# A change to a kernel

A Trainium2 kernel in Tile. Each change is traced through the code before it is run; then its result is given, and at the end why.

## The inputs

From the reference program:

~~~python
D_MODEL = 1024
BATCH = 1
SEQ = 1024
DEPTH = 1
N_META = 16
BLOCK = 128
PAD = BLOCK - N_META
WINDOW = 128
A_HEADS = 8
A_KV_HEADS = 2
A_HEAD_DIM = 64
B_HEADS = 8
B_HEAD_DIM = 64
B_Q_RANK = 256
B_KV_RANK = 128
IDX_HEADS = 4
IDX_DIM = 64
TOPK_MAX = 256
N_BUCKETS = 32
MAX_DISTANCE = 128
TOTAL_HEADS = A_HEADS + B_HEADS
D_FF = -(-8 * D_MODEL // (3 * 256)) * 256
EPS = 1e-6
NEG = -1e30
IN_WIDTHS = (A_HEADS * A_HEAD_DIM, A_KV_HEADS * A_HEAD_DIM, A_KV_HEADS * A_HEAD_DIM,
             B_Q_RANK, B_KV_RANK, IDX_HEADS * IDX_DIM, IDX_DIM, IDX_HEADS, 2 * D_MODEL)
IN_SPLITS = tuple(sum(IN_WIDTHS[:i + 1]) for i in range(len(IN_WIDTHS) - 1))
D_IN = sum(IN_WIDTHS)
kernel_name = "hybrid_gated_swa_sink_dsa_mla_block"
_drawn_inputs = setup_inputs
def setup_inputs(seed: int = 0) -> dict:
    key = jax.random.key(seed)
    ks = jax.random.split(key, 24)
    f32 = jnp.float32
    def dense(k, shape, fan_in):
        return jax.random.normal(k, shape, f32) * (fan_in ** -0.5)
    def gain(k, shape):
        return 1.0 + 0.05 * jax.random.normal(k, shape, f32)
    return {
        "x": jax.random.normal(ks[0], (BATCH, SEQ, D_MODEL), f32),
        "meta_tokens": jax.random.normal(ks[1], (N_META, D_MODEL), f32),
        "attn_norm_g": gain(ks[2], (DEPTH, D_MODEL)),
        "w_in": dense(ks[3], (DEPTH, D_MODEL, D_IN), D_MODEL),
        "b_gates": 0.02 * jax.random.normal(ks[4], (DEPTH, 2 * D_MODEL), f32),
        "q_norm_g": gain(ks[5], (DEPTH, B_Q_RANK)),
        "kv_norm_g": gain(ks[6], (DEPTH, B_KV_RANK)),
        "w_uq": dense(ks[7], (DEPTH, B_Q_RANK, B_HEADS * B_HEAD_DIM), B_Q_RANK),
        "w_uk": dense(ks[8], (DEPTH, B_KV_RANK, B_HEADS, B_HEAD_DIM), B_KV_RANK),
        "w_uv": dense(ks[9], (DEPTH, B_KV_RANK, B_HEADS, B_HEAD_DIM), B_KV_RANK),
        "idx_k_ln_g": gain(ks[10], (DEPTH, IDX_DIM)),
        "idx_k_ln_b": 0.02 * jax.random.normal(ks[11], (DEPTH, IDX_DIM), f32),
        "sinks": 0.5 * jax.random.normal(ks[12], (DEPTH, A_HEADS), f32),
        "rel_bias": 0.2 * jax.random.normal(ks[13], (N_BUCKETS, TOTAL_HEADS), f32),
        "w_branch_a": dense(ks[14], (DEPTH, A_HEADS * A_HEAD_DIM, D_MODEL), A_HEADS * A_HEAD_DIM),
        "w_branch_b": dense(ks[15], (DEPTH, B_HEADS * B_HEAD_DIM, D_MODEL), B_HEADS * B_HEAD_DIM),
        "w_out": dense(ks[16], (DEPTH, D_MODEL, D_MODEL), D_MODEL),
        "ffn_norm_g": gain(ks[17], (DEPTH, D_MODEL)),
        "w_ffn_gate": dense(ks[18], (DEPTH, D_MODEL, D_FF), D_MODEL),
        "w_ffn_up": dense(ks[19], (DEPTH, D_MODEL, D_FF), D_MODEL),
        "w_ffn_down": dense(ks[20], (DEPTH, D_FF, D_MODEL), D_FF),
        "final_norm_g": gain(ks[21], (D_MODEL,)),
    }
def setup_inputs(seed=0):
    import zlib
    import numpy as np
    out = dict(_drawn_inputs(seed))
    spreads = {}
    factors = {'attn_norm_g': 3.31,
     'b_gates': 8.0,
     'q_norm_g': 8.0,
     'kv_norm_g': 7.14,
     'idx_k_ln_g': 5.895,
     'idx_k_ln_b': 8.0,
     'sinks': 64.0,
     'rel_bias': 2.898,
     'ffn_norm_g': 6.502}
    for name, (base, spread) in spreads.items():
        noise = np.random.default_rng([zlib.crc32(name.encode()), seed]).standard_normal(out[name].shape)
        drawn = base * np.exp(spread * noise) if base else spread * noise
        out[name] = jnp.asarray(drawn.astype(out[name].dtype))
    for name, factor in factors.items():
        out[name] = (out[name] * factor).astype(out[name].dtype)
    return out
~~~

## The kernel

This version passes the check below. Parts that the changes do not touch are left out, as marked.

~~~python
from contextlib import ExitStack, nullcontext
import numpy as np
import concourse.bass as bass
from concourse import mybir
from concourse.masks import make_identity
F32 = mybir.dt.float32
F32R = mybir.dt.float32r
BF = mybir.dt.bfloat16
I32 = mybir.dt.int32
U16 = mybir.dt.uint16
I16 = mybir.dt.int16
AF = mybir.ActivationFunctionType
# ... lines 13 to 16 left out
P = 128
D = 1024
KC = D // P
T = 1024
NB = T // P
NM = 16
C = NM + T
# ... lines 24 to 28 left out
EPS = 1e-6
NBUCK = 32
NT = 383
UNIT = 1024
WOUT_AT = {1: ("11",), 3: ("12",), 5: ("22",), 7: ("21",)}
HALF1 = (4, 5, 6, 7, 0, 1, 2, 3)
WINOGRAD = {"m1": ("11", "11", None, ((0, 0, ALU.add),)), "m2": ("12", "21", None, ((0, 0, ALU.add),)),
            "m3": ("s4", "22", "m5", ((0, 1, ALU.add),)), "m4": ("22", "t4", None, ((1, 0, ALU.subtract),)),
            "m5": ("s1", "t1", None, ((1, 1, ALU.add),)), "m6": ("s2", "t2", "m1", ((0, 1, ALU.add),)),
            "m7": ("s3", "t3", "m6", ((1, 0, ALU.add), (1, 1, ALU.add)))}
# ... lines 39 to 55 left out
ACT_ROWS = ((7, 2), (5, 3))
ONP = (("p", 2), ("dp", 1), ("dp", 1), ("dp", 1), ("p", 2), ("p", 2), ("p", 2), ("p", 2))
WA = dict(tag="wa", unit=512, bufs=6)
# ... lines 59 to 61 left out
def width(j):
    return NM + P * (j + 1)
# ... lines 64 to 71 left out
    res, at = [], 0
# ... lines 73 to 76 left out
def block_kernel(tc, nc, I, out):
    es = ExitStack()
    with es:
        dr = es.enter_context(tc.tile_pool(name="dr", bufs=1, space=DRAM))
        const = es.enter_context(tc.tile_pool(name="const", bufs=1))
        Program(tc, nc, I, out, dr, const).run()
class Program:
    def __init__(self, tc, nc, I, out, dr, const):
        self.tc, self.nc, self.I, self.out, self.dr, self.const = tc, nc, I, out, dr, const
# ... lines 86 to 89 left out
        self.ps_es.close()
        for name, n in (("mm", mm), ("sp", sp), ("tp", tp), ("pv", pv), ("gp", gp)):
            if n:
                pool = self.ps_es.enter_context(self.tc.tile_pool(name=name, bufs=n, space=PSUM, reuse_waits="tile"))
                setattr(self, name, pool)
    def pool(self, name, bufs=1, side=None):
        return self.tc.tile_pool(name=name, bufs=bufs, side=side, reuse_waits="tile")
# ... lines 97 to 111 stand in the diff
        lv = lo.rearrange("p (m e) q -> p m e q", e=2)
        for e in range(2):
            own, other = slice(64 * e, 64 * e + 64), slice(64 - 64 * e, 128 - 64 * e)
            nc.scalar.activation(hv[own, :, e, :], ps[own], AF.Copy, scale=scale)
            nc.vector.scalar_tensor_tensor(lv[:64, :, e, :], ps[own], scale, hv[own, :, e, :].bitcast(F32),
                                           op0=ALU.mult, op1=ALU.subtract)
            nc.gpsimd.tensor_scalar(hv[other, :, e, :], hv[own, :, e, :].bitcast(F32), 1.0, 1.0, op0=ALU.mult, op1=ALU.mult)
# ... lines 119 to 123 left out
    def stack(self, ps, own, dst):
        nc = self.nc
        if own.start == 0:
            nc.scalar.copy(dst[:64], ps[own])
            nc.vector.tensor_sub(dst[64:], ps[own], dst[:64].bitcast(F32))
        else:
            nc.scalar.copy(dst[64:], ps[own])
            nc.gpsimd.tensor_scalar(dst[:64], dst[64:].bitcast(F32), 1.0, 1.0, op0=ALU.mult, op1=ALU.mult)
            nc.vector.tensor_sub(dst[64:], ps[own], dst[64:].bitcast(F32))
    def weights(self, pool, src, tag="w", unit=UNIT, raw_bufs=2, bufs=None, lo_dve=False, size=None, raw_pool=None):
        nc = self.nc
        tags = tag if isinstance(tag, tuple) else [f"{tag}_{nm}" for nm in ("hi", "lo", "raw")]
        srcs = src if isinstance(src, list) else [src]
        p, kc = srcs[0].shape[:2]
        n = sum(a.shape[2] for a in srcs)
        per = min(kc, max(1, unit // n))
        out = []
        for k0 in range(0, kc, per):
            kn = min(per, kc - k0)
            t = []
            for nm, dt, bf in zip(tags, (F32R, F32R, F32), (bufs, bufs, raw_bufs)):
                tl = (raw_pool if raw_pool and dt == F32 else pool).tile([p, size or unit], dt, name=nm, tag=nm, bufs=bf)
                t.append(tl[:, :kn * n].rearrange("p (k n) -> p k n", k=kn))
            at = 0
            for a in srcs:
                nc.sync.dma_start(t[2][:, :, at:at + a.shape[2]], a[:, k0:k0 + kn, :])
                at += a.shape[2]
            nc.scalar.copy(t[0], t[2])
            (nc.vector if lo_dve else nc.gpsimd).tensor_sub(t[1], t[2], t[0].bitcast(F32))
            out += [(t[0][:, k, :], t[1][:, k, :]) for k in range(kn)]
        return out
    def matmul(self, *args, **kw):
        mm = self.nc.tensor.matmul(*args, **kw)
        self.tensor_insts.append(mm.ins)
        return mm
    def transpose(self, *args):
        mm = self.nc.tensor.transpose(*args)
        self.tensor_insts.append(mm.ins)
        return mm
    def mm3(self, ps, terms, after=None, start=True, stop=True, **kw):
        n = len(terms)
        for i, (lh, ll, rh, rl) in enumerate(terms):
            for k, (a, b) in enumerate(((lh, rh), (lh, rl), (ll, rh))):
                first = next(after) if after else None
                with self.tc.issue_after(first) if first else nullcontext():
                    mm = self.matmul(ps, a, b, start=start and i + k == 0, stop=stop and i == n - 1 and k == 2, **kw)
        return mm.ins
    def rsqrt(self, pool, v, n, tag):
        nc = self.nc
        y = pool.tile([P, n], F32, name=f"{tag}_y", tag=f"{tag}_y", bufs=1)
        a = pool.tile([P, n], F32, name=f"{tag}_a", tag=f"{tag}_a", bufs=1)
        nc.gpsimd.tensor_tensor(y, v, self.power[:, :n], op=ALU.pow)
        nc.vector.tensor_mul(a, y, y)
        nc.vector.scalar_tensor_tensor(a, a, -0.5, v, op0=ALU.mult, op1=ALU.mult)
        nc.vector.scalar_tensor_tensor(y, a, 1.5, y, op0=ALU.add, op1=ALU.mult)
        return y
# ... lines 180 to 184 left out
    def setup(self, tmp):
        nc, I, const = self.nc, self.I, self.const
# ... lines 187 to 198 left out
        at = 0
# ... lines 200 to 209 left out
        pt = self.tp.tile([P, 512], F32, name="tp", tag="tp")
        nc.tensor.transpose(pt[:, :rows], raw, self.ident[:rows, :rows])
        nc.vector.tensor_copy(self.vec, pt[:, :rows])
# ... lines 213 to 218 left out
    def setup_late(self):
        nc = self.nc
        nc.vector.tensor_scalar(self.nsink, self.sink, -1.0, None, op0=ALU.mult)
        pt = self.tp.tile([P, 512], F32, name="tp", tag="tp")
        nc.tensor.transpose(pt[:, :2], self.ln, self.ident[:2, :2])
        nc.vector.tensor_copy(self.lnT, pt[:, :2])
    def bias_tables(self, tmp):
        nc, I = self.nc, self.I
# ... lines 227 to 242 left out
    def load_bias(self, dst, k, h=0):
        src = self.bias_dram[k][:, :, :]
        skew = bass.AP(tensor=src.tensor, offset=src.offset + 127 + NT * h, ap=[[8 * NT - 1, P], [NT, dst.shape[1]], [1, 256]])
        self.nc.sync.dma_start(dst, skew)
    def phase1(self):
        nc, I = self.nc, self.I
        self.wq_dram, self.bq_dram = [[[self.dr.tile([P, 512], F32, name=f"{nm}_dram{m}{h}") for h in range(2)] for m in range(4)]
# ... lines 250 to 264 left out
        self.wg = self.xh_es.enter_context(self.pool("wg", side="right"))
# ... lines 266 to 269 left out
        self.xt = [xtp.tile([P, KC, NM + 512], F32R, name=f"xt{i}") for i in range(2)]
# ... lines 271 to 274 left out
        at = [0, 0, 2 * sum(width(j) for j in (5, 4, 2, 1)), 0]
# ... lines 276 to 280 left out
        with self.pool("x") as xp, self.pool("setup") as tmp:
            self.load_x(xp)
            self.setup(tmp)
            self.norm_x(xp)
# ... lines 285 to 287 left out
        self.qnp = wa.enter_context(self.pool("qn"))
        self.wq0 = self.latent_weights()
        with self.pool("idx") as ip:
            self.indexer(ip)
        self.wp = wa.enter_context(self.pool("wa"))
        self.spread_bias()
        n1 = len(self.tensor_insts)
        search = self.select_topk(tk)
# ... lines 296 to 304 stand in the diff
        self.swa_es = ExitStack()
        self.window_setup(self.swa_es.enter_context(self.pool("swa")))
        for g in range(2):
            for b in range(NB):
                self.window_block(g, b, (self.pv, "pv"))
        self.swa_es.close()
        self.gates(0, n1, n2, len(self.tensor_insts))
        self.xt_es.close()
    def load_x(self, xp):
        nc, I = self.nc, self.I
        self.xtiles = {}
        for b in (0, 1, 2, 3, NB, 4, 5, 6, 7):
            n = NM if b == NB else P
            t = self.xtiles[b] = xp.tile([n, D], F32, name=f"x{b}")
# ... lines 319 to 323 left out
    def load_index_weights(self):
        nc, src = self.nc, self.win(1152, 324)
        for k in range(KC):
            raw = self.wg.tile([P, 512], F32, name="wa_raw", tag="wa_raw", bufs=2)[:, :324]
            nc.sync.dma_start(raw, src[:, k])
            hi, lo = self.wi[k]
            nc.scalar.copy(hi, raw)
            nc.gpsimd.tensor_sub(lo, raw, hi.bitcast(F32))
    def gate_weights(self, c):
        return self.weights(self.wg, self.win(1476 + P * c, P), raw_pool=self.wg, unit=512, bufs=WB)
    def norm_x(self, xp):
# ... lines 335 to 347 stand in the diff
                if i % 2 == 0:
                    nc.scalar.activation(junk[0][:n, :], tiles[b], AF.Square, accum_out=ss[:n, i:i + 1])
                else:
# ... lines 351 to 357 stand in the diff
                    nc.scalar.activation(tiles[b], tiles[b], AF.Copy, scale=r[:n, i:i + 1])
                else:
                    nc.vector.tensor_scalar(tiles[b], tiles[b], r[:n, i:i + 1], None, op0=ALU.mult)
            for k in range(KC):
                pool, tag = rings[k % len(rings)]
                pt = pool.tile([P, 512], F32, name=tag, tag=tag)
                for i in range(4):
                    nc.tensor.transpose(pt[:, P * i:P * i + P], tiles[4 * half + i][:, P * k:P * k + P], self.ident)
# ... lines 366 to 371 stand in the diff
                mv = xp.tile([P, KC, NM], F32, name="mv")
                nc.vector.tensor_mul(mv, pt[:, :P].rearrange("p (k t) -> p k t", k=KC),
                                     self.vec[:, gcol:gcol + KC].unsqueeze(2).to_broadcast([P, KC, NM]))
                self.split(mv, *[t[:, :, :NM] for t in self.xt])
    def tok(self, b):
        return slice(0, NM) if b == NB else slice(NM + P * b, NM + P * b + P)
    def x_parts(self, k, c):
        first = NM + 512
# ... lines 380 to 385 left out
    def win(self, lo, n):
        return self.I["w_in"][0][:, lo:lo + n].rearrange("(k p) n -> p k n", p=P)
    def indexer(self, ip):
        nc, I = self.nc, self.I
# ... lines 390 to 396 left out
        for b in [NB] + list(range(NB)):
            n = NM if b == NB else P
            ps = self.mm.tile([P, 512], F32, name="ps", tag="ps")
            lo = 68 if b == NB else 0
            self.mm3(ps[:n, lo:324], self.x_terms(b, w, slice(lo, 324)))
# ... lines 402 to 408 left out
            nc.scalar.copy(dup, ps[:, :256].rearrange("p (h d) -> p h d", h=4).unsqueeze(2).to_broadcast([P, 4, 2, 64]))
            pt = self.tp.tile([P, 512], F32, name="tp", tag="tp")
            for h in range(4):
                self.transpose(pt[:, P * h:P * h + P], dup[:, h].rearrange("p o d -> p (o d)"), self.ident)
            iqts[b] = [wk.tile([P, 4, P], F32R, name=f"{nm}{b}") for nm in ("iqh", "iql")]
            self.split(pt.rearrange("p (h q) -> p h q", h=4), *iqts[b])
        NBP = NB + 1
        mu = ip.tile([P, NBP], F32, name="mu")
        nc.vector.tensor_reduce(mu, ik, axis=AX.X, op=ALU.add)
# ... lines 418 to 422 left out
        nc.vector.tensor_reduce(var, sq, axis=AX.X, op=ALU.add)
        nc.vector.tensor_scalar(var, var, 1.0 / 64, EPS, op0=ALU.mult, op1=ALU.add)
        r = self.rsqrt(ip, var, NBP, "rk")
# ... lines 426 to 430 left out
        for bs in ([NB], [0, 1, 2, 3], [4, 5, 6, 7]):
            pt = self.tp.tile([P, 512], F32, name="tp", tag="tp")
            n = NM if bs[0] == NB else P
            for i, b in enumerate(bs):
                self.transpose(pt[:, n * i:n * i + n], ikd[:n, b].rearrange("p o d -> p (o d)"), self.ident[:n, :n])
            c = slice(self.tok(bs[0]).start, self.tok(bs[-1]).stop)
            nc.vector.tensor_scalar(val[:, c], pt[:, :n * len(bs)], self.lnT[:, 0:1], self.lnT[:, 1:2], op0=ALU.mult, op1=ALU.add)
            nc.scalar.copy(ikT[:, c], val[:, c])
# ... lines 439 to 442 left out
        for j in range(1, NB):
            W = width(j)
            iqt = iqts[j]
            for h in range(4):
# ... lines 447 to 456 left out
                if h == 0:
                    nc.vector.tensor_scalar(s, r[:, :W], wcol, 0.0, op0=ALU.mult, op1=ALU.add)
                else:
                    nc.vector.scalar_tensor_tensor(s, r[:, :W], wcol, s, op0=ALU.mult, op1=ALU.add)
# ... lines 461 to 471 left out
    def latent_weights(self):
        nc, src = self.nc, self.win(768, 256)
        parts = [self.qnp.tile([P, 2, T], F32R, name=f"wq{k}", tag=f"qn{k}", bufs=1).rearrange("p a (k n) -> p (a k) n", n=256)
                 for k in range(2)]
        for k in range(0, KC, 2):
            raw = self.wg.tile([P, 512], F32, name="wa_raw", tag="wa_raw", bufs=2).rearrange("p (k n) -> p k n", k=2)
            nc.sync.dma_start(raw, src[:, k:k + 2, :])
            hi, lo = [t[:, k:k + 2] for t in parts]
            nc.scalar.copy(hi, raw)
            nc.gpsimd.tensor_sub(lo, raw, hi.bitcast(F32))
        return [(parts[0][:, k], parts[1][:, k]) for k in range(KC)]
    def proj_tokens(self, lp):
        nc = self.nc
        NBP = NB + 1
        self.lraw = lp.tile([P, NBP, 384], F32, name="lraw")
        junk = lp.tile([P, 256], F32, name="junk")
        ss = lp.tile([P, 2 * NBP], F32, name="ssq")
        nc.vector.memset(ss, 1.0)
        for part in range(2):
            n0 = 256 if part == 0 else 128
            cols = [self.win(640, 128), self.win(1024, 128)]
            w = self.weights(self.wp, raw_pool=self.wg, src=cols, **WA) if part else self.wq0
            for b in list(range(NB)) + ([NB] if part else []):
                n = NM if b == NB else P
                ps = self.bank()
                self.mm3(ps[:n, :256], self.x_terms(b, w, slice(0, 256)))
                src = ps[:n, 256 - n0:256]
                nc.scalar.activation(junk[:n, :n0], src, AF.Square, accum_out=ss[:n, NBP * part + b:NBP * part + b + 1])
                nc.scalar.copy(self.lraw[:n, b, 256 * part:256 * part + n0], src)
                if part:
                    vraw = lp.tile([P, P], F32, name="vraw", tag="vraw", bufs=3)
                    nc.scalar.copy(vraw[:n], ps[:n, :P])
                    nc.sync.dma_start(self.wv_dram[:n, b], vraw[:n])
            half = ss[:, NBP * part:NBP * part + NBP]
            nc.vector.tensor_scalar(half, half, 1.0 / n0, EPS, op0=ALU.mult, op1=ALU.add)
        rlat = self.rsqrt(lp, ss, 2 * NBP, "rlat")
        for b in [NB] + list(range(NB)):
            n = NM if b == NB else P
            for part, cc in list(enumerate((slice(0, 256), slice(256, 384))))[b // NB:]:
                r = rlat[:n, part * NBP + b:part * NBP + b + 1]
                self.scaled = nc.vector.tensor_scalar(self.lraw[:n, b, cc], self.lraw[:n, b, cc], r, None, op0=ALU.mult).ins
    def latents(self, lp):
        nc, raw = self.nc, self.lraw
        self.ck = [lp.tile([P, C], F32R, name=f"ck{k}") for k in range(2)]
        self.qn = [self.qnp.tile([P, 2, T], F32R, name=f"qn{k}", tag=f"qn{k}", bufs=1) for k in range(2)]
        scales = [self.vec[:, self.col["q_norm_g"] + c:][:, :1] for c in range(2)] + [self.vec[:, self.col["kv_norm_g"]:][:, :1]]
        for bs in ([NB], [0, 1, 2, 3], [4, 5, 6, 7]):
            n = NM if bs[0] == NB else P
            c0 = 2 if n == NM else 0
            for c in range(c0, 3):
                pt = self.tp.tile([P, 512], F32, name="tp", tag="tp")
                for i, b in enumerate(bs):
# ... lines 524 to 530 stand in the diff
        return pool.tile([P, 512], F32, name=tag, tag=tag)
    def stored(self, lp, ps, dst, scale=None):
        n, m = ps.shape
        t = lp.tile([P, 512], F32, name="st", tag="st", bufs=4)[:n, :m]
        if scale is None:
            self.nc.scalar.copy(t, ps)
        else:
            self.nc.scalar.activation(t, ps, AF.Copy, scale=scale)
        self.nc.sync.dma_start(dst, t)
    def sparse_inputs(self, lp):
        I, ck, qn = self.I, self.ck, self.qn
        kw = dict(raw_pool=self.wg, **WA)
        wuq = self.weights(self.wp, I["w_uq"][0].rearrange("(k p) n -> p k n", p=P), **kw)
        wuk = self.weights(self.wp, I["w_uk"].rearrange("o c h d -> c o (h d)"), **kw)
        wuv = self.weights(self.wp, I["w_uv"].rearrange("o c h d -> c o (h d)"), **kw)
        for m in range(4):
            wc = slice(P * m, P * m + P)
            for h in range(2):
                ps = self.bank()
                c = slice(512 * h, 512 * h + 512)
                self.mm3(ps, [(wuq[k][0][:, wc], wuq[k][1][:, wc], qn[0][:, k, c], qn[1][:, k, c]) for k in range(2)])
                self.stored(lp, ps, self.bq_dram[m][h])
            at = 0
            for n in SPL:
                ps = self.bank()
                self.mm3(ps[:, :n], [(wuk[0][0][:, wc], wuk[0][1][:, wc], ck[0][:, at:at + n], ck[1][:, at:at + n])])
                self.stored(lp, ps[:, :n], self.bk_dram[m][:, at:at + n])
                at += n
        for b in range(NB + 1):
            n, c = NM if b == NB else P, self.tok(b)
            ps = self.bank()
            self.mm3(ps[:n], [(ck[0][:, c], ck[1][:, c], *wuv[0])])
            self.stored(lp, ps[:n], self.bv_dram[:n, b])
    def feature_cols(self, ps, w, wcols, lo, n, after=None):
# ... lines 565 to 570 stand in the diff
            ps = self.bank()
# ... lines 572 to 584 stand in the diff
    def window_setup(self, ap):
        nc = self.nc
        NBP = NB + 1
        self.ap = ap
        self.bt_a = ap.tile([P, 8, 256], F32, name="bt_a")
        self.load_bias(self.bt_a, 0)
        self.window_masks()
# ... lines 592 to 596 left out
        for n, bs in ((NM, slice(NB, NBP)), (P, slice(0, NB))):
            nc.sync.dma_start(raw[:n, bs].rearrange("p b h d -> p b (h d)"), self.wv_dram[:n, bs])
            nc.scalar.copy(va[:n, bs, :, 0, :], raw[:n, bs])
            nc.vector.tensor_sub(va[:n, bs, :, 1, :], raw[:n, bs], va[:n, bs, :, 0, :].bitcast(F32))
# ... lines 601 to 604 left out
    def stacked(self, pool, dst, src, bufs=1):
        nc = self.nc
        raw = pool.tile([P, (NB + 1) * P], F32, name="kraw", tag="kraw", bufs=bufs)[:, :C]
        self.doubled(raw, src)
        nc.scalar.copy(dst, raw)
        nc.vector.tensor_sub(dst[64:], raw[64:], dst[64:].bitcast(F32))
    def window_queries(self, g, u):
        nc, ap = self.nc, self.ap
        raw = ap.tile([P, 4, 256], F32, name="qraw", tag="qraw", bufs=1)
        for m in range(2):
            src = self.wq_dram[2 * g + m][u // 2][:, 256 * (u % 2):256 * (u % 2) + 256]
            self.doubled(raw[:, 2 * m:2 * m + 2], src.rearrange("(e d) q -> d e q", e=2))
        hi, lo = ap.tile([P, 4, 256], F32R, name="qhi", tag="qhi", bufs=2), self.qlo_a[u % 2]
        nc.scalar.copy(hi, raw)
        (nc.gpsimd if g + u else nc.vector).tensor_sub(lo[:64], raw[:64], hi[:64].bitcast(F32))
        return hi, lo
    def window_block(self, g, b, accp):
# ... lines 622 to 625 left out
        qc = slice(P * (b % 2), P * (b % 2) + P)
        W = 144 if b == 0 else 256
        k0 = NM + P * (b - 1) if b else 0
        pr = ap.tile([P, 4, 256], F32, name="pa", tag="pa", bufs=NPA)
        nm = ap.tile([P, 4], F32, name="nma", tag="nma", bufs=3)
        for hp in range(2):
            ps = self.sp.tile([P, 512], F32, name="s", tag="s")
            for e in range(2):
# ... lines 634 to 637 left out
                nc.vector.tensor_tensor_reduce(out=pr[:, h, :W], in0=s, in1=self.bt_a[:, 4 * g + h, 256 - W:], scale=-1.0,
                                               scalar=self.nsink[:, 4 * g + h:4 * g + h + 1], op0=ALU.add, op1=ALU.min,
                                               accum_out=nm[:, h:h + 1])
# ... lines 641 to 644 left out
        for h in range(4):
            nc.scalar.activation(pr[:, h, :W], pr[:, h, :W], AF.Exp, bias=nm[:, h:h + 1], scale=-1.0, accum_out=su[:, h:h + 1])
# ... lines 647 to 651 left out
        tiles = [(NB, 0, NM), (0, NM, P)] if b == 0 else [(b - 1, 0, P), (b, P, P)]
        for i, (blk, at, n) in enumerate(tiles):
            pt = self.tp.tile([P, 512], F32, name="tp", tag="tp")
            for h in range(4):
                self.transpose(pt[:n, P * h:P * h + P], pr[:, h, at:at + n], self.ident)
            t = [ap.tile([P, 512], F32R, name=nm_, tag=nm_, bufs=2) for nm_ in ("pth", "ptl")]
            if n == NM:
                for k in range(2):
                    self.clear(t[k])
            self.split(pt[:n], t[0][:n], t[1][:n])
# ... lines 662 to 667 left out
    def merge_heads(self, acc, o):
        nc = self.nc
        a = acc.rearrange("p (c e) q -> p c e q", e=2)
        for e in range(2):
            d = o[64 * e:64 * e + 64]
            nc.scalar.copy(d, a[64:, :, e, :])
            nc.vector.tensor_add(d, a[:64, :, e, :], d)
    def select_topk(self, ap):
# ... lines 676 to 678 left out
        self.causal(self.mask[0][:, NM:], P, 0, NEG)
# ... lines 680 to 682 left out
        self.lows = [None] + [h.bitcast(U16) for h in self.high[1:]]
        places = {j: i for i, j in enumerate((*DVE_ROWS, *[j for g in ACT_ROWS for j in g]))}
        col = lambda t, j: t[:, places[j]:places[j] + 1]
        nd = len(DVE_ROWS)
        searches = [self.search_act(ap, f"g{i}", g, thr[:, places[g[0]]:places[g[0]] + len(g)]) for i, g in enumerate(ACT_ROWS)]
        searches.append(self.search_dve(ap, DVE_ROWS, thr[:, :nd]))
        for _ in range(16):
# ... lines 690 to 697 stand in the diff
            nc.vector.tensor_scalar(self.mask[j], self.scores[j], col(thr, j), None, op0=ALU.is_gt, op1=ALU.add, accum_out=col(cnt, j))
        nc.vector.tensor_scalar(cnt, cnt, -1.0, float(TOPK), op0=ALU.mult, op1=ALU.add)
        for j in range(1, NB):
            W = width(j)
            s, t = self.scores[j], col(thr, j)
            eq = self.mask[j]
            rank = self.high[j].bitcast(I16)
            nc.vector.tensor_scalar(eq[:, :W], s, t, None, op0=ALU.is_equal)
            nc.vector.tensor_tensor_scan(rank[:, :W], eq[:, :W], eq[:, :W], 0.0, op0=ALU.add, op1=ALU.max)
            nc.vector.scalar_tensor_tensor(eq[:, :W], rank[:, :W], col(cnt, j), eq[:, :W], op0=ALU.is_le, op1=ALU.mult)
            nc.vector.scalar_tensor_tensor(eq[:, :W], s, t, eq[:, :W], op0=ALU.is_gt, op1=ALU.add)
            nc.vector.tensor_scalar(self.mask[j], eq[:, :W], -1.0, -NEG, op0=ALU.add, op1=ALU.mult)
            self.causal(self.mask[j][:, W - P:], P, 0, NEG)
    def low_halves(self, j, equal, sign, base):
        nc = self.nc
        half = self.mask[j].bitcast(U16)
        src = self.scores[j].bitcast(U16).rearrange("p (n e) -> p n e", e=2)[:, :, 0]
        nc.gpsimd.tensor_scalar(half, src, sign, base, op0=ALU.mult, op1=ALU.add)
        nc.vector.scalar_tensor_tensor(self.lows[j], *equal, half, op0=ALU.is_equal, op1=ALU.mult)
    def search_dve(self, ap, rows, thr):
# ... lines 718 to 721 left out
        def count(op, at, src, out=cnt):
            for i, j in enumerate(rows):
                nc.vector.tensor_scalar(self.mask[j], src[j], at[:, i:i + 1], None, op0=op, op1=ALU.add, accum_out=out[:, i:i + 1])
# ... lines 725 to 730 left out
        nc.vector.tensor_scalar(sign, base, -2.0 / 65535, 1.0, op0=ALU.mult, op1=ALU.add)
        count(ALU.is_gt, thr, self.high, need)
        nc.vector.tensor_scalar(need, need, -1.0, float(TOPK), op0=ALU.mult, op1=ALU.add)
        for i, j in enumerate(rows):
            c = slice(i, i + 1)
            self.low_halves(j, (self.high[j], thr[:, c]), sign[:, c], base[:, c])
        nc.vector.memset(low, 32768.0)
        for k in range(15, -1, -1):
            count(ALU.is_ge, low, self.lows)
            nc.vector.tensor_sub(cnt, cnt, need)
            nc.vector.tensor_scalar(cnt, cnt, 0.0, 0.5 if k else 1.0, op0=ALU.is_ge, op1=ALU.subtract)
            nc.vector.scalar_tensor_tensor(low, cnt, float(1 << k), low, op0=ALU.mult, op1=ALU.add)
# ... lines 743 to 746 left out
    def search_act(self, ap, tag, rows, thr):
# ... lines 748 to 758 left out
        def count(src, at, out, scale=1.0):
            for i, j in enumerate(rows):
                nc.scalar.activation(self.mask[j], src[j], AF.Sign, bias=at[:, i:i + 1], scale=scale, accum_out=out[:, i:i + 1])
        def bits(src):
            for k in range(15, -1, -1):
                count(src, b, acc, 2.0 ** -k)
                m = 2.0 if k else 1.0
                g.tensor_scalar(T1, b, m, 1.0, op0=ALU.mult, op1=ALU.add)
# ... lines 767 to 771 left out
        g.tensor_scalar(T0, b, -1.0, 0.5, op0=ALU.mult, op1=ALU.add)
        g.tensor_scalar(b, b, 1.0, -1.0, op0=ALU.mult, op1=ALU.add)
        count(keys, b, acc)
        g.tensor_scalar(base, T0, 0.0, 65535.0, op0=ALU.is_lt, op1=ALU.mult)
        g.tensor_scalar(sign, base, -2.0 / 65535, 1.0, op0=ALU.mult, op1=ALU.add)
        for i, j in enumerate(rows):
            g.tensor_scalar(bar[:, i:i + 1], acc[:, i:i + 1], -1.0, float(2 * TOPK - 2 * width(j)), op0=ALU.mult, op1=ALU.add)
        for i, j in enumerate(rows):
            o = slice(i, i + 1)
# ... lines 781 to 783 left out
        g.tensor_scalar(T1, b, -1.0, 0.5, op0=ALU.mult, op1=ALU.add)
# ... lines 785 to 787 left out
        nc.vector.tensor_scalar(h, T0, 1.0, 0.0, op0=ALU.mult, op1=ALU.add)
# ... lines 789 to 792 left out
    def gates(self, *cuts):
        behind, n, marks = list(self.tensor_insts), (32 - LATE) * KC * 3, [None] * GSP[0]
# ... lines 795 to 802 left out
    def gate(self, c, half, w, marks, both=False):
# ... lines 804 to 807 left out
        ps = pool.tile([P, 512], F32, name=tag, tag=tag)
        self.feature_cols(ps, w, slice(0, P), NM + 512 * half, 512, marks)
        t = self.wg.tile([P, 512], F32, name="gt", tag="gt", bufs=2)
        nc.scalar.activation(t, ps, AF.Tanh, scale=0.5, bias=self.vec[:, b0 + c:b0 + c + 1])
        nc.gpsimd.tensor_scalar(t, t, 0.5, 0.5, op0=ALU.mult, op1=ALU.add)
        nc.sync.dma_start(self.gate_dram[half][c], t)
    def phase_b(self):
        nc, I = self.nc, self.I
        self.psum(0, *BP, 1, 1)
        self.marks = []
        with self.pool("kv", side="right") as kvp, self.pool("slb", side="right") as wp:
            qlo = [wp.tile([P, 2, 256], F32R, name=f"qlo{k}") for k in range(2)]
            for t in qlo:
                self.clear_lo(t)
            first = self.queries(wp, 0, ORDER[0][0], qlo[0])
            pm = [wp.tile([P, 256], F32R, name=f"pm{k}") for k in range(4)]
            self.vm = [wp.tile([P, 2, P], F32R, name=f"vm{k}") for k in range(2)]
# ... lines 825 to 830 left out
            for pr in range(4):
                kb, vb = kv
                bt = wp.tile([P, 2, 256], F32, name="bt_b", tag="bt_b", bufs=2)
                self.load_bias(bt, 1, 2 * pr)
                for i, sb in enumerate(ORDER[pr]):
                    q = self.queries(wp, pr, sb, qlo[i % 2]) if pr + i else first
                    self.sparse_block(wp, pr, sb, q, kb, vb, pm, bt)
# ... lines 838 to 842 left out
            self.branch_b(0, self.wg, iter([self.marks[min(len(self.marks) - 1, int(len(self.marks) * a))] for a in at]))
        self.mask_es.close()
    def keys_values(self, kvp, pr):
# ... lines 846 to 851 left out
        wc = slice(P * pr, P * pr + P)
        nc.sync.dma_start(raw.rearrange("p b h d -> p b (h d)"), self.bv_dram[:, :NB, wc])
        nc.scalar.copy(vb[:, :, :, 0, :], raw)
        nc.vector.tensor_sub(vb[:, :, :, 1, :], raw, vb[:, :, :, 0, :].bitcast(F32))
        raw = kvp.tile([64, 64], F32, name="mraw", tag="mraw", bufs=1)
        for e in range(2):
            r = slice(32 * e, 32 * e + NM)
            nc.sync.dma_start(raw[r], self.bv_dram[:NM, NB, P * pr + 64 * e:P * pr + 64 * e + 64])
            v = self.vm[pr % 2][r, e]
            nc.scalar.copy(v[:, :64], raw[r])
            nc.gpsimd.tensor_sub(v[:, 64:], raw[r], v[:, :64].bitcast(F32))
        return kb, vb
    def queries(self, wp, pr, sb, lo):
        nc = self.nc
        raw = wp.tile([P, 2, 256], F32, name="qraw", tag="qraw", bufs=2)
        src = self.bq_dram[pr][sb // 2][:, 256 * (sb % 2):256 * (sb % 2) + 256]
        self.doubled(raw, src.rearrange("(e d) q -> d e q", e=2))
        hi = wp.tile([P, 2, 256], F32R, name="qhi", tag="qhi", bufs=2)
        nc.scalar.copy(hi, raw)
        nc.vector.tensor_sub(lo[:64], raw[:64], hi[:64].bitcast(F32))
        return hi, lo
    def sparse_block(self, wp, pr, sb, q, kb, vb, pm, bt):
        nc = self.nc
        pmq = wp.tile([P, 2, 64], F32, name="pmq", tag="pmq", bufs=2)
        nc.gpsimd.memset(pmq, 0.0)
        rs = wp.tile([P, 2, 2], F32, name="rs", tag="rs", bufs=3)
        prs = {}
        for e in range(2):
            for par in range(2):
                p = prs[par, e] = wp.tile([P, C], F32, name="pb", tag="pb", bufs=NPB)
                self.softmax_row(wp, 2 * sb + par, q, e, P * par, kb, bt, p,
                                 pmq[:, par, 32 * e:32 * e + NM], rs[:, par, e:e + 1])
        self.weighted_values(wp, pr, sb, prs, pmq, rs, vb, pm)
    def softmax_row(self, wp, j, q, h, qc, kb, bt, p, pmq, rs):
# ... lines 886 to 888 left out
        st = wp.tile([P, 4], F32, name="st", tag="st", bufs=6)
        near = wp.tile([P, 256], F32, name="near", tag="near", bufs=NEARB)
        nc.gpsimd.tensor_add(near[:, 256 - nw:], bt[:, h, 256 - nw:], self.mask[j][:, W - nw:])
        init = -LOW
        for at, n in pieces(W):
# ... lines 894 to 904 left out
    def weighted_values(self, bp2, pr, sb, prs, pmq, rs, vb, pm):
# ... lines 906 to 912 left out
        pt = self.tp.tile([P, 512], F32, name="tp", tag="tp")
# ... lines 914 to 919 left out
        for e in range(2):
            for r in range(0, 2 * sb + 2, 2):
                last = r == 2 * sb
                pt = self.tp.tile([P, 512], F32, name="tp", tag="tp")
# ... lines 924 to 944 left out
    def load_o(self, pool, src, raw_bufs, bufs=8, lo_pool=True, ring=None):
# ... lines 946 to 954 left out
    def out_weights(self, pool, nh, lo_dve=False):
        return self.weights(pool, self.I["w_out"][0][:, 512 * nh:512 * nh + 512].rearrange("(k p) n -> p k n", p=P), lo_dve=lo_dve)
    def branch_a(self):
        nc, I = self.nc, self.I
# ... lines 959 to 980 left out
    def branch_b(self, half, gp, marks=None):
        nc, I, pool = self.nc, self.I, self.wg
        o = self.load_o(pool, self.ob_dram[half], 2, lo_pool=False, ring=gp if half else self.xhp, bufs=4 if half else 8)
        banks = ((self.gp, "gps"), (self.tp, "tp"), (self.sp, "s"), (self.tp, "tp"), (self.sp, "s"))
        for at, m in enumerate(HALF1 if half else range(KC)):
# ... lines 986 to 991 left out
            bank, tag = banks[m % len(banks) if half else 0]
# ... lines 993 to 1003 left out
    def load_out_weights(self, at):
        for name in WOUT_AT.get(at, ()):
            i, j = int(name[0]) - 1, int(name[1]) - 1
            src = self.I["w_out"][0][512 * i:512 * i + 512, 512 * j:512 * j + 512].rearrange("(k p) n -> p k n", p=P)
            with self.tc.issue_after(self.mixed_in):
                self.nc.sync.dma_start(self.W[name], src)
    def phase_mix(self):
        nc, I = self.nc, self.I
# ... lines 1012 to 1016 left out
        self.fwp = self.f_es.enter_context(self.pool("fwp"))
        xp = mes.enter_context(self.pool("mixed"))
# ... lines 1019 to 1050 left out
    def winograd(self, a, b, kc, order, banks, done=None):
        nc = self.nc
        a, b, sums = dict(a), dict(b), {}
        def combine(d, name, dst, x, y, op):
            for k in range(kc):
                nc.vector.tensor_tensor(d[dst][:, k], d[x][:, k], d[y][:, k], op=op)
            d[name] = d[dst]
        sub, plus = ALU.subtract, ALU.add
        for at, name in enumerate(order):
# ... lines 1060 to 1071 left out
            ps4 = sums[name] = sums[old] if old else banks(name)
            ops = []
            rows = name == "m4" and done
            for k in range(kc):
                ops.append((self.parts(a[an][:, k], self.fwp, ("fhl",), 4, False), self.parts(b[bn][:, k], self.rp, ("th", "tl"), NTH, False)))
            for k, i in [(k, i) for i in range(4) for k in range(kc)] if rows else [(k, i) for k in range(kc) for i in range(4)]:
                c = slice(P * i, P * i + P)
# ... lines 1079 to 1082 left out
                for half, nh, op in to:
                    h = self.h1[:, 4 * half + i, 512 * nh:512 * nh + 512]
                    nc.vector.tensor_tensor(h, h, ps4[i], op=op)
                    if done and (name, half, nh) in (("m3", 0, 1), ("m2", 0, 0), ("m7", 1, 1), ("m4", 1, 0)):
                        done(4 * half + i, nh)
    def open_h1(self, hp):
        self.hp = hp
        self.h1 = hp.tile([P, NB, D], F32, name="h1")
        self.ss = hp.tile([P, NB, 2], F32, name="ss")
    def squares(self, b, nh):
        ss = self.ss[:, b, nh:nh + 1]
        junk = self.fwp.tile([P, 512], F32, name="sq", tag="fs", bufs=2)
        self.nc.scalar.activation(junk, self.h1[:, b, 512 * nh:512 * nh + 512], AF.Square, accum_out=ss)
    def row_scale(self, b):
        nc = self.nc
        t = self.hp.tile([P, 3], F32, name="rh", tag="rh", bufs=4)
        v, y, z = [t[:, k:k + 1] for k in range(3)]
        nc.vector.tensor_scalar(v, self.ss[:, b, :1], self.ss[:, b, 1:], D * EPS, op0=ALU.add, op1=ALU.add)
        nc.gpsimd.tensor_tensor(y, v, self.power[:, :1], op=ALU.pow)
        nc.vector.scalar_tensor_tensor(z, y, y, v, op0=ALU.mult, op1=ALU.mult)
        self.scaled_dve = nc.vector.scalar_tensor_tensor(y, z, -3.0, y, op0=ALU.add, op1=ALU.mult).ins
        return y
    def norm_scaled(self, b):
        nc = self.nc
        r = self.row_scale(b)
        x = self.xs[b] = self.hp.tile([P, D], F32, name="xs", tag="xs", bufs=2)
        self.scaled_act = nc.scalar.activation(x, self.h1[:, b, :], AF.Copy, scale=r).ins
    def norm_transposed(self, b):
        nc, x = self.nc, self.xs[b]
        gcol = self.col["ffn_norm_g"]
        for kh in range(2):
            pt = self.sp.tile([P, 512], F32, name="s", tag="s")
            for k in range(4):
                nc.tensor.transpose(pt[:, P * k:P * k + P], x[:, 512 * kh + P * k:512 * kh + P * k + P], self.ident)
            g = self.vec[:, gcol + 4 * kh:gcol + 4 * kh + 4]
            dst = self.B[f"{kh + 1}{b // 4 + 1}"]
            nc.vector.tensor_mul(dst[:, :, P * (b % 4):P * (b % 4) + P], pt.rearrange("p (k t) -> p k t", k=4),
                                 g.unsqueeze(2).to_broadcast([P, 4, P]))
    def phase_ffn(self):
        nc, I = self.nc, self.I
        es = ExitStack()
        tp = es.enter_context(self.pool("tok"))
        B = self.B
# ... lines 1126 to 1131 left out
        for at, n in CUTS:
# ... lines 1133 to 1151 left out
    def operand(self, name):
        nc, hi = self.nc, self.Bhi[name]
        if name not in self.Blo:
            raw = self.B[name]
            pool, tag = next(self.places)
            lo = self.Blo[name] = pool.tile([P, 4, 512], F32R, name=f"l{name}", tag=tag, bufs=1)
            for k in range(4):
                nc.scalar.copy(hi[:, k], raw[:, k])
                nc.vector.tensor_sub(lo[:, k], raw[:, k], hi[:, k].bitcast(F32))
        return hi, self.Blo[name]
    def parts(self, src, ring, tags, bufs, lo_pool):
# ... lines 1163 to 1167 left out
        self.split(src, hi, lo, lo_pool=lo_pool)
        return hi, lo
    def ffn_hidden(self, ap, q):
        nc, I, wp = self.nc, self.I, self.fwp
        raws = [{}, {}]
        for kh in range(2):
            for a, nm in zip(raws, ("w_ffn_gate", "w_ffn_up")):
                r = wp.tile([P, 4, 256], F32, name="fr", tag="fr", bufs=4)
                with self.tc.issue_after(self.mixed_in) if q == 0 else nullcontext():
# ... lines 1177 to 1179 left out
        def weight(a, name):
            if name == "s2":
                t = wp.tile([P, 2, 4, P], F32, name="fs", tag="fs", bufs=2)
# ... lines 1183 to 1191 left out
            t = wp.tile([P, 2, 4, P], F32R, name="fhl", tag="fhl", bufs=4)
            hi, lo = t[:, 0], t[:, 1]
            nc.scalar.copy(hi, a[name])
            (nc.gpsimd if q else nc.vector).tensor_sub(lo, a[name], hi.bitcast(F32))
            return hi, lo
        def product(wname, bname, banks=None):
            w = [weight(a, wname) for a in raws]
            first = banks is None
# ... lines 1200 to 1209 left out
        def copies(banks):
            out = [ap.tile([P, 512], F32, name="ft", tag="ft", bufs=8) for _ in range(2)]
            for k in range(2):
                nc.scalar.copy(out[k], banks[k])
# ... lines 1214 to 1245 left out
            nc.sync.dma_start(self.act_dram[nm][q], t)
    def ffn_down(self):
        nc, I, kc = self.nc, self.I, NF // 2
        wd, b = self.I["w_ffn_down"][0], {}
        groups = [(k, min(4, kc - k)) for k in range(0, kc, 4)]
        homes = {"11": ("h11", "h21", "b11"), "12": ("ht2", "b21", "ht1"), "22": ("bt2", "ht3", "bt1"), "21": ("h22", "b12", "ht4")}
        rings, turn = ("bt4", "spare"), 0
# ... lines 1253 to 1259 stand in the diff
            if fresh:
                b[fresh] = []
            last = name == "m4"
            ops = []
            pool, tag = (self.sp, "s") if name in ("m5", "m2") else (self.mm, "ps")
            ps4 = sums[name] = sums[old] if old else [pool.tile([P, 512], F32, name=tag, tag=tag) for _ in range(4)]
            for g, (k0, n) in enumerate(groups):
# ... lines 1267 to 1274 left out
                for i in range(n):
# ... lines 1276 to 1293 left out
                    else:
                        t = self.fwp.tile([P, 2, 512], F32R, name="fhl", tag="fhl", bufs=4)
                        u = self.ring.tile([P, 2, 512], F32R, name="yhl", tag="yhl", bufs=3)
                        op = t[:, 0], t[:, 1], u[:, 0], u[:, 1]
                    split(x, *op[:2])
                    split(y, *op[2:])
                    ops.append(op)
            if name == "m1":
                with self.tc.issue_after(dma.ins):
                    for t in range(NB):
                        nc.sync.dma_start(self.h1[:, t, :], self.h1_dram[t])
            if name == "m7":
                gain = self.fwp.tile([P, D], F32, name="gain", tag="fs", bufs=2)
                nc.sync.dma_start(gain, I["final_norm_g"].unsqueeze(0).to_broadcast([P, D]))
                nc.gpsimd.tensor_scalar(gain, gain, -16.0, 1.0, op0=ALU.mult, op1=ALU.mult)
            for k, i in [(k, i) for i in range(4) for k in range(kc)] if last else [(k, i) for k in range(kc) for i in range(4)]:
                c = slice(P * i, P * i + P)
                xh, xl, yh, yl = ops[k]
                self.mm3(ps4[i], [(xh[:, c], xl[:, c], yh, yl)], start=not old and k == 0, stop=k == kc - 1, skip_group_check=bool(old))
                if k < kc - 1:
                    continue
                for half, nh, op in to:
                    t = 4 * half + i
                    h = self.h1[:, t, 512 * nh:512 * nh + 512]
# ... lines 1318 to 1328 stand in the diff
            if mode[nh] == "p":
                nc.scalar.activation(y[:, c], self.h1[:, b, c], AF.Copy, scale=r)
                nc.gpsimd.tensor_mul(y[:, c], y[:, c], gain[:, c])
            else:
                nc.vector.scalar_tensor_tensor(y[:, c], self.h1[:, b, c], r, gain[:, c], op0=ALU.mult, op1=ALU.mult)
            nc.sync.dma_start(self.out[0, P * b:P * b + P, c], y[:, c])
_INS = ["x", "meta_tokens", "attn_norm_g", "w_in", "b_gates", "q_norm_g", "kv_norm_g", "w_uq", "w_uk", "w_uv",
        "idx_k_ln_g", "idx_k_ln_b", "sinks", "rel_bias", "w_branch_a", "w_branch_b", "w_out", "ffn_norm_g",
# ... lines 1337 to 1339 left out
    half = NBUCK // 2
# ... lines 1341 to 1346 left out
def kernel(**inputs):
# ... lines 1348 to 1353 left out
    I = {k: nc.dram_tensor(f"in_{k}", a.shape, mybir.dt.from_np(a.dtype), kind="ExternalInput").ap() for k, a in arrays.items()}
    out = nc.dram_tensor("out_y", (1, T, D), F32, kind="ExternalOutput").ap()
# ... lines 1356 to 1359 left out
~~~

## The check

Each version is built for the chip and then run in the instruction-level simulator with its race detector on. The run must end, and the outputs must be finite and agree with the reference within bounds. A version can fail by a data race, a semaphore race, a deadlock, NaN or inf, wrong values, a read of memory that it has not written, or a refusal by the build. The simulator fills memory that was never written with NaN and refuses most reads of bytes that still belong to an earlier tile. Tile gives a tile its slot at its first write; tiles of one tag take their slots in the order in which the code first writes them, while other ready work may be reordered; a deadlock over slots is found when the kernel is built.

## Change 1, to the kernel above

~~~diff
--- before.py
+++ after.py
@@ -97,15 +97,16 @@
     def split(self, ps, hi, lo, scale=None, lo_pool=False):
         nc = self.nc
         if scale is None:
-            nc.scalar.copy(hi, ps)
+            a = nc.scalar.copy(hi, ps)
         else:
-            nc.scalar.activation(hi, ps, AF.Copy, scale=scale)
+            a = nc.scalar.activation(hi, ps, AF.Copy, scale=scale)
         if lo_pool:
-            nc.gpsimd.tensor_sub(lo, ps, hi.bitcast(F32))
+            b = nc.gpsimd.tensor_sub(lo, ps, hi.bitcast(F32))
         elif scale is None:
-            nc.vector.tensor_sub(lo, ps, hi.bitcast(F32))
+            b = nc.vector.tensor_sub(lo, ps, hi.bitcast(F32))
         else:
-            nc.vector.scalar_tensor_tensor(lo, ps, scale, hi.bitcast(F32), op0=ALU.mult, op1=ALU.subtract)
+            b = nc.vector.scalar_tensor_tensor(lo, ps, scale, hi.bitcast(F32), op0=ALU.mult, op1=ALU.subtract)
+        return a.ins, b.ins
     def spread(self, ps, hi, lo, scale):
         nc = self.nc
         hv = hi.rearrange("p (m e) q -> p m e q", e=2)
@@ -296,9 +297,10 @@
         next(search)
         with self.pool("lt") as lp:
             self.proj_tokens(lp)
+            self.window_keys(lp)
+            self.latents(lp)
             next(search, None)
             self.window_inputs(lp)
-            self.latents(lp)
             self.sparse_inputs(lp)
         n2 = len(self.tensor_insts)
         self.wa_es.close()
@@ -335,13 +337,13 @@
         nc, I = self.nc, self.I
         gcol = self.col["attn_norm_g"]
         tiles = self.xtiles
-        st = [xp.tile([P, 5], F32, name=f"ss{h}") for h in range(2)]
+        st = [xp.tile([P, 4], F32, name=f"ss{h}") for h in range(2)]
         for h in range(2):
             nc.vector.memset(st[h], 1.0)
         rings = ((self.tp, "tp"), (self.sp, "s"), (self.mm, "ps"), (self.tp, "tp"), (self.sp, "s"), (self.mm, "ps"))
         junk = [xp.tile([P, D], F32, name=f"junk{i}") for i in range(2)]
         for half in range(2):
-            blocks = list(range(4 * half, 4 * half + 4)) + ([NB] if half == 0 else [])
+            blocks = list(range(4 * half, 4 * half + 4))
             ss = st[half]
             for i, b in enumerate(blocks):
                 n = tiles[b].shape[0]
@@ -351,7 +353,7 @@
                     nc.vector.tensor_tensor_reduce(out=junk[1][:n, :], in0=tiles[b], in1=tiles[b], scale=1.0, scalar=0.0,
                                                    op0=ALU.mult, op1=ALU.add, accum_out=ss[:n, i:i + 1])
             nc.vector.tensor_scalar(ss, ss, 1.0 / D, EPS, op0=ALU.mult, op1=ALU.add)
-            r = self.rsqrt(xp, ss, 5, f"rx{half}")
+            r = self.rsqrt(xp, ss, 4, f"rx{half}")
             for i, b in enumerate(blocks):
                 n = tiles[b].shape[0]
                 if i == 3:
@@ -366,6 +368,12 @@
                 cols = slice(NM + 512 * half, NM + 512 * half + 512)
                 self.split(pt, *self.x_parts(k, cols), scale=self.vec[:, gcol + k:gcol + k + 1])
             if half == 0:
+                m = tiles[NB]
+                sm = xp.tile([P, 1], F32, name="ssm")
+                nc.vector.memset(sm, 1.0)
+                nc.scalar.activation(junk[0][:NM, :], m, AF.Square, accum_out=sm[:NM])
+                nc.vector.tensor_scalar(sm, sm, 1.0 / D, EPS, op0=ALU.mult, op1=ALU.add)
+                nc.vector.tensor_scalar(m, m, self.rsqrt(xp, sm, 1, "rxm")[:NM], None, op0=ALU.mult)
                 pt = self.tp.tile([P, 512], F32, name="tp", tag="tp")
                 for k in range(KC):
                     nc.tensor.transpose(pt[:, NM * k:NM * k + NM], tiles[NB][:, P * k:P * k + P], self.ident[:NM, :NM])
@@ -524,7 +532,7 @@
                     self.transpose(pt[:, n * i:n * i + n], raw[:n, b, P * c:P * c + P], self.ident[:n, :n])
                 at = self.tok(bs[0]).start - (0 if c == 2 else NM)
                 dst = self.ck if c == 2 else [t[:, c] for t in self.qn]
-                self.split(pt[:, :n * len(bs)], *[t[:, at:at + n * len(bs)] for t in dst], scale=scales[c])
+                self.scaled_act, self.scaled = self.split(pt[:, :n * len(bs)], *[t[:, at:at + n * len(bs)] for t in dst], scale=scales[c])
     def bank(self):
         self.alt += 1
         pool, tag = ((self.mm, "ps"), (self.sp, "s"))[self.alt % 2]
@@ -565,6 +573,14 @@
         self.mm3(ps, [(w[k][0][:, wcols], w[k][1][:, wcols], *self.x_parts(k, slice(lo, lo + n)))
                       for k in range(KC)], after)
     def window_inputs(self, lp):
+        for g in range(2):
+            w = self.weights(self.wp, raw_pool=self.wg, src=self.win(256 * g, 256), **WA)
+            for h in range(2):
+                for m in range(2):
+                    ps = self.bank()
+                    self.feature_cols(ps, w, slice(P * m, P * m + P), NM + 512 * h, 512)
+                    self.stored(lp, ps, self.wq_dram[2 * g + m][h], 0.125)
+    def window_keys(self, lp):
         w = self.weights(self.wp, raw_pool=self.wg, src=self.win(512, 128), **WA)
         at = 0
         for n in (264, 264, 512):
@@ -572,13 +588,6 @@
             self.feature_cols(ps[:, :n], w, slice(0, P), at, n)
             self.stored(lp, ps[:, :n], self.wk_dram[:, at:at + n])
             at += n
-        for g in range(2):
-            w = self.weights(self.wp, raw_pool=self.wg, src=self.win(256 * g, 256), **WA)
-            for h in range(2):
-                for m in range(2):
-                    ps = self.bank()
-                    self.feature_cols(ps, w, slice(P * m, P * m + P), NM + 512 * h, 512)
-                    self.stored(lp, ps, self.wq_dram[2 * g + m][h], 0.125)
     def doubled(self, dst, src):
         for o in range(2):
             self.nc.sync.dma_start(dst[64 * o:64 * o + 64], src)
@@ -690,8 +699,9 @@
             for s in searches:
                 next(s)
         yield
-        with self.tc.issue_after(self.scaled):
-            next(searches[-1])
+        for s in searches:
+            with self.tc.issue_after(self.scaled if s is searches[-1] else self.scaled_act):
+                next(s)
         while searches:
             searches = [s for s in searches if next(s, None) is not None]
         for j in range(1, NB):
@@ -1253,7 +1263,7 @@
         def split(src, hi, lo):
             nc.scalar.copy(hi, src)
             nc.vector.tensor_sub(lo, src, hi.bitcast(F32))
-        sums, gain = {}, None
+        sums, gain, outs = {}, None, {}
         for name in ("m1", "m5", "m6", "m3", "m7", "m2", "m4"):
             an, bn, old, to = WINOGRAD[name]
             fresh = {"m1": "11", "m5": "12", "m6": "22", "m2": "21"}.get(name)
@@ -1318,11 +1328,21 @@
                     nc.vector.tensor_tensor(h, h, ps4[i], op=op)
                     if (name, half, nh) in (("m3", 0, 1), ("m2", 0, 0), ("m7", 1, 1), ("m4", 1, 0)):
                         self.squares(t, nh)
+                        if nh == half:
+                            outs[t] = self.fwp.tile([P, D], F32, name="y", tag="fr", bufs=4)
+                        if nh == 1 and half == 1:
+                            nc.gpsimd.tensor_mul(outs[t][:, 512:], self.h1[:, t, 512:], gain[:, 512:])
                         if nh == 0:
-                            self.final(t, self.fwp.tile([P, D], F32, name="y", tag="fr", bufs=4), gain)
+                            self.final(t, outs[t], gain)
     def final(self, b, y, gain):
         nc = self.nc
         r = self.row_scale(b)
+        if b >= NB // 2:
+            nc.vector.scalar_tensor_tensor(y[:, :512], self.h1[:, b, :512], r, gain[:, :512], op0=ALU.mult, op1=ALU.mult)
+            nc.scalar.activation(y[:, 512:], y[:, 512:], AF.Copy, scale=r)
+            for nh in range(2):
+                nc.sync.dma_start(self.out[0, P * b:P * b + P, 512 * nh:512 * nh + 512], y[:, 512 * nh:512 * nh + 512])
+            return
         mode, n = ONP[(b + 4) % 8]
         for nh in range(0, 2, n):
             c = slice(512 * nh, 512 * nh + 512 * n)
~~~

### Trace

1. The hunks, in order.
- `split` now returns the ScalarE instruction and the subtracting instruction. Operands are unchanged.
- `phase1` calls `window_keys` and `latents` before `next(search, None)`; `window_inputs` follows.
- `norm_x`: the `ss` tiles shrink from 5 to 4 columns, block NB leaves the half 0 list, and `rsqrt` gets n=4.
- `norm_x`, new block: `sm` [128,1], tiles `rxm_y` and `rxm_a`, `junk[0][:16]`, and `tiles[NB]` in place.
- `latents`: sets `self.scaled_act` and `self.scaled`.
- `window_inputs` is divided; the key part becomes `window_keys`.
- `select_topk`: after the bare `yield`, every search advances once, under an edge.
- `ffn_down`: `outs` dict, tag "fr" tiles [128,1024], with an early GpSimd multiply at m7.
- `final`: a new path for b >= 4.

2. `split` return values. Does each branch bind both names? `a` is bound in both arms of the first if, and `b` in all three arms of the second. `self.split(src, hi, lo, lo_pool=lo_pool)` in `parts` drops the result. In `latents`, scale is given and lo_pool is False, so `b` is a VectorE instruction and `a` a ScalarE one, which matches the two names.

3. `phase1` order. Does `latents` read anything that is written later? It reads `self.lraw`, scaled in `proj_tokens`. Its `qn{k}` tiles (bufs=1) succeed the `wq{k}` tiles, whose last readers are the matmuls in `proj_tokens` for part 0, already traced. `window_keys` uses `wa` weights, `bank()` and "st" (bufs=4), each tile freed by its own readers. `sparse_inputs` reads `self.ck` and `self.qn` later still. No read is moved ahead of its writer.

4. `select_topk` edges. `self.scaled` and `self.scaled_act` are set on the last trip of `latents` (blocks 4..7, c=2), before `next(search, None)` resumes. The edges run to instructions that do not depend on the resumed search. Can `next(s)` exhaust an ACT search? `bits` has a 16-trip loop, and a second half follows it for the low bits, so step 17 lies inside the generator as far as the printed lines show; its yields are in left-out lines. The `while` then finishes the rest. Each search owns its own rows.

5. `norm_x`, meta row. Who writes `sm`? `memset(sm, 1.0)` fills 128 rows, and the Square writes `sm[:NM]`. The in-place tensor_scalar reads 128 finite rows. `rsqrt(xp, sm, 1, "rxm")` reads `self.power[:, :1]`, made by `setup`, which runs before `norm_x`. `[:NM]` gives a [16,1] scalar for `m` of [16,1024], all starting at partition 0. The transpose of `tiles[NB]` comes after it. The row is scaled exactly once, because NB is no longer in `blocks`. Half 0 has 4 blocks for 4 columns, i=0..3, and so does half 1. Growth is three tiny tiles.

6. `ffn_down`, which trigger fires when. The order is m1, m5, m6, m3, m7, m2, m4. Targets from `WINOGRAD`: m3 gives (0,1); m7 gives (1,0),(1,1); m2 gives (0,0); m4 gives (1,0).
- m3, (0,1), t=0..3: `squares` only, since nh != half.
- m7, (1,1), t=4..7: `nh == half`, so `outs[4..7]` are made, and `nc.gpsimd.tensor_mul(outs[t][:, 512:], ...)` writes them at once. `gain` was loaded at the start of m7.
- m2, (0,0), t=0..3: `nh == half`, so `outs[0..3]` are made and `final(t)` is called.
- m4, (1,0), t=4..7: nh=0, so `final(t, outs[t], gain)` uses the tiles from m7.
The dictionary always holds the key before use, and the values multiply the same three factors in another order.

7. Slots of "fr", with `bufs=4`. The four GpSimd writes at m7 are the first writes of `outs[4]`, `outs[5]`, `outs[6]` and `outs[7]`: four slots, all taken. Their last readers are the output DMAs in `final(4..7)`, traced at m4. The next "fr" tile in order is `outs[0]`, first written in `final(0)` at m2 by `nc.scalar.activation(y[:, c], ..., scale=r)` (`ONP[4]` is "p", 2). It needs the slot of one of `outs[4..7]`, so it must wait for an m4 final.

8. Could that wait be met, the scheduler being free to run m4 ahead of the blocked writes? m4's matmuls take `self.mm` banks and m2's take `self.sp`; m2's adds into `h1` and its squares need no "fr" tile. So the matmuls of m4, its subtraction into `h1` and its squares can be issued while `outs[0]` waits. The "fr" wait alone does not yet close a cycle on the printed lines. `final(4)` has to be followed further.

9. What does `final(4)` need? `r = self.row_scale(b)` makes `t = self.hp.tile([P, 3], F32, name="rh", tag="rh", bufs=4)`. By code order, the "rh" tiles of the finals are b=0, 1, 2, 3 at m2, then b=4 at m4. Any earlier "rh" tiles from the norm have readers that are long traced and free. `row_scale(0..3)` does not touch "fr", so those four tiles fill the four slots. Each is read last as `r` by its own write of `y`: for b=0..3 the writes into `outs[0..3]`, all still blocked by step 7.
- The fifth "rh" tile, for b=4, is first written by the tensor_scalar into `v`. It needs one of rh(0..3) released.
- rh(0) is released after `final(0)` writes `outs[0]`.
- `outs[0]` needs a slot from `outs[4..7]`.
- `outs[4]` is released after its DMAs, which read what is scaled by rh(4); `outs[5..7]` need rh(5..7), which come after rh(4).
The chain returns to rh(4). Every edge is a data edge or a slot edge of one tag in code order, so no reordering of ready work can break it.

10. Could another slot help? Both counts are 4 in the printed calls, and "fr" is used with `bufs=4` in `ffn_hidden` too. Freeing rh(1..3) needs `outs[1..3]`, which come behind `outs[0]` in the same tag. In the old code each `y` tile was first written inside its own `final`, after its own row scale, so no tile was held over m2.

11. `final`, new path, for completeness. The VectorE write covers columns 0..511 and the in-place ACT scaling 512..1023, which the GpSimd multiply has filled. All operands are in SBUF, and the DMAs cover both halves. `h1[:, t, 512:]` is final at m7 for half 1, since the later m4 only touches (1,0). This part is sound, but it is never reached.

12. Weighing. The search reordering and the meta row leave no fault in the printed lines. The four "fr" slots held by `outs[4..7]` across m2, joined with the four "rh" slots, form a cycle on every schedule. Such a slot deadlock is found when the kernel is built, before any simulated value. The forecast is a deadlock.

Verdict before the run: it deadlocks (chance of passing: 3 in 100).

### Result

The version deadlocked.

~~~text
DeadlockException: Deadlock detected!
Tile y_14258 (needed by I-14264, InstActivation from kernel.py::1350) is waiting for a slot of tag 'fr' of pool 'fwp' (bufs=4); all of that tag's slots are held by y_14005, y_14014, y_14023, y_14032.
Tile rh_14433 (needed by I-14434, InstTensorScalarPtr from kernel.py::1110) is waiting for a slot of tag 'rh' (without tag= or offset=, a tile's tag is its name) of pool 'h2' (bufs=4); all of that tag's slots are held by rh_14259, rh_14274, rh_14289, rh_14304.
If the tiles on a line above must be live at the same time, raise bufs= for their tag or give some of them another tag.
  line 1376, in kernel: with tile.TileContext(nc, schedule_with_timeline_sim=True) as tc:
~~~

## Trying a fix

Steps 7 and 9 found it: y_14258 is `outs[0]`, and the four held "fr" tiles are `outs[4..7]`; rh_14433 belongs to b=4. The early product needs a home outside "fr"; `h1[:, t, 512:]`, already final, supplies one without taking more space.

~~~diff
--- before.py
+++ after.py
@@ -1264,5 +1264,5 @@
             nc.scalar.copy(hi, src)
             nc.vector.tensor_sub(lo, src, hi.bitcast(F32))
-        sums, gain, outs = {}, None, {}
+        sums, gain = {}, None
         for name in ("m1", "m5", "m6", "m3", "m7", "m2", "m4"):
             an, bn, old, to = WINOGRAD[name]
@@ -1329,10 +1329,8 @@
                     if (name, half, nh) in (("m3", 0, 1), ("m2", 0, 0), ("m7", 1, 1), ("m4", 1, 0)):
                         self.squares(t, nh)
-                        if nh == half:
-                            outs[t] = self.fwp.tile([P, D], F32, name="y", tag="fr", bufs=4)
                         if nh == 1 and half == 1:
-                            nc.gpsimd.tensor_mul(outs[t][:, 512:], self.h1[:, t, 512:], gain[:, 512:])
+                            nc.gpsimd.tensor_mul(self.h1[:, t, 512:], self.h1[:, t, 512:], gain[:, 512:])
                         if nh == 0:
-                            self.final(t, outs[t], gain)
+                            self.final(t, self.fwp.tile([P, D], F32, name="y", tag="fr", bufs=4), gain)
     def final(self, b, y, gain):
         nc = self.nc
@@ -1340,5 +1338,5 @@
         if b >= NB // 2:
             nc.vector.scalar_tensor_tensor(y[:, :512], self.h1[:, b, :512], r, gain[:, :512], op0=ALU.mult, op1=ALU.mult)
-            nc.scalar.activation(y[:, 512:], y[:, 512:], AF.Copy, scale=r)
+            nc.scalar.activation(y[:, 512:], self.h1[:, b, 512:], AF.Copy, scale=r)
             for nh in range(2):
                 nc.sync.dma_start(self.out[0, P * b:P * b + P, 512 * nh:512 * nh + 512], y[:, 512 * nh:512 * nh + 512])
~~~

Each "fr" output tile is again first written inside its own `final`, after its row scale, so the m2 finals release their slots before m4 needs any. The in-place product follows the `squares` read, and m4 touches only columns 0..511 of half 1, so no raw value is lost. Tile sizes and counts do not grow. The remaining risk is a fault in the search, meta-row or reordered projection parts that the deadlock hid. Chance of passing: 90 in 100.

The patched version passed the check.

The run confirms that the build no longer deadlocks and that outputs stay in bounds; the patched version was not run on a chip. The patch cures the fault. It adds one order that the separate tiles did not need: the in-place product must wait until `squares` has read the same columns of `h1`. The product does overwrite the raw upper half of those rows; what holds is that no later instruction needs those raw values. The early GpSimd product stays, now in place in `h1`; the early output tiles and the raw upper half of those rows are given up. The early product did not strictly need a home outside "fr": a fifth slot for "fr" or for "rh", or a tag of their own for `outs[4..7]`, would also break the cycle, if space allows; no run tested any of these.

## Why change 1 failed

The deciding rule comes from the stated check and settles at build time: a tag's slots are granted at first write, in code order, and two full tags deadlock when the holders of each can be released only after a waiting tile of the other gets its slot. Before the change each `y` was first written inside its own `final`, after its own row scale, so no output tile waited for a later product's row scale.

On a chip. The build stops while the instructions are being ordered, so no program exists and nothing reaches a chip.

The trace in hindsight. The forecast was right. Step 9 decided it, after step 7 found the four "fr" slots held and step 8 rightly refused to call that wait alone a cycle.

Steps 3 and 4 rested partly on left-out lines: the yields inside the searches and the `wa` lifetimes. The patched version keeps the search reordering, the moved `latents` and the meta row, so their doubts are closed for the check as a whole, though no run tested one of them alone.

To carry over. When a tile's first write is moved ahead of other tiles of its tag, count the slots it holds until its last reader. Then follow each blocked write to the other tags whose slots it keeps, here "rh", and ask whether the releasing code needs one of those.
